# A change to a kernel

A Trainium2 kernel in raw Bass. Each change is traced through the code before it is run; then its result is given, and at the end why.

## The inputs

From the reference program:

~~~python
D_MODEL = 1024
BATCH = 1
SEQ = 256
DEPTH = 2
HEAD_DIM = 64
ROPE_THETA = 10000.0
EPS = 1e-6
SWA_WIDTH = D_MODEL // 2
SWA_Q_HEADS = SWA_WIDTH // HEAD_DIM
SWA_KV_HEADS = SWA_Q_HEADS // 4
SWA_GROUP = SWA_Q_HEADS // SWA_KV_HEADS
WINDOW = 128
BLOCK = 128
DIFF_V_DIM = 2 * HEAD_DIM
DIFF_WIDTH = D_MODEL - SWA_WIDTH
DIFF_HEADS = DIFF_WIDTH // DIFF_V_DIM
MIX_WIDTH = SWA_WIDTH + DIFF_WIDTH
COL_QA = SWA_Q_HEADS * HEAD_DIM
COL_KA = SWA_KV_HEADS * HEAD_DIM
COL_VA = SWA_KV_HEADS * HEAD_DIM
COL_QD = DIFF_HEADS * 2 * HEAD_DIM
COL_KD = DIFF_HEADS * 2 * HEAD_DIM
COL_VD = DIFF_HEADS * DIFF_V_DIM
IN_COLS = COL_QA + COL_KA + COL_VA + COL_QD + COL_KD + COL_VD
SPLITS = [COL_QA, COL_QA + COL_KA, COL_QA + COL_KA + COL_VA,
          COL_QA + COL_KA + COL_VA + COL_QD,
          COL_QA + COL_KA + COL_VA + COL_QD + COL_KD]
D_FF = 3584
N_EXPERTS = 8
TOP_K = 2
MOE_ROWS = 256
N_DENSE = (DEPTH + 1) // 2
N_MOE = DEPTH // 2
N_MOD = 6
def setup_inputs(seed: int = 0) -> dict:
    key = jax.random.key(seed)
    ks = jax.random.split(key, 24)
    f32 = jnp.float32
    nrm = lambda k, shape, s: jax.random.normal(k, shape, f32) * s
    D, F, E = D_MODEL, D_FF, N_EXPERTS
    return {
        "x": nrm(ks[0], (BATCH, SEQ, D), 1.0),
        "c": nrm(ks[1], (BATCH, D), 1.0),
        "positions": jnp.broadcast_to(jnp.arange(SEQ, dtype=jnp.int32)[None, :], (BATCH, SEQ)),
        "ada_w": nrm(ks[2], (DEPTH, D, N_MOD * D), D ** -0.5),
        "ada_b": nrm(ks[3], (DEPTH, N_MOD * D), 0.02),
        "norm_mix_g": 1.0 + nrm(ks[4], (DEPTH, D), 0.02),
        "norm_ffn_g": 1.0 + nrm(ks[5], (DEPTH, D), 0.02),
        "w_in": nrm(ks[6], (DEPTH, D, IN_COLS), D ** -0.5),
        "w_out": nrm(ks[7], (DEPTH, MIX_WIDTH, D), MIX_WIDTH ** -0.5),
        "sink": nrm(ks[8], (DEPTH, SWA_Q_HEADS), 0.5),
        "lam_q1": nrm(ks[9], (DEPTH, HEAD_DIM), 0.1),
        "lam_k1": nrm(ks[10], (DEPTH, HEAD_DIM), 0.1),
        "lam_q2": nrm(ks[11], (DEPTH, HEAD_DIM), 0.1),
        "lam_k2": nrm(ks[12], (DEPTH, HEAD_DIM), 0.1),
        "subln_g": 1.0 + nrm(ks[13], (DEPTH, DIFF_V_DIM), 0.02),
        "ffn_w_gate": nrm(ks[14], (N_DENSE, D, F), D ** -0.5),
        "ffn_w_up": nrm(ks[15], (N_DENSE, D, F), D ** -0.5),
        "ffn_w_down": nrm(ks[16], (N_DENSE, F, D), F ** -0.5),
        "router_w": nrm(ks[17], (N_MOE, D, E), D ** -0.5),
        "moe_w_gate": nrm(ks[18], (N_MOE, E, D, F), D ** -0.5),
        "moe_w_up": nrm(ks[19], (N_MOE, E, D, F), D ** -0.5),
        "moe_w_down": nrm(ks[20], (N_MOE, E, F, D), F ** -0.5),
        "final_g": 1.0 + nrm(ks[21], (D,), 0.02),
    }
def setup_inputs(seed=0):
    import zlib
    import numpy as np
    out = dict(_drawn_inputs(seed))
    spreads = {}
    factors = {'norm_mix_g': 2.72,
     'sink': 64.0,
     'lam_q1': 4.274,
     'lam_q2': 2.974,
     'subln_g': 3.343,
     'final_g': 7.581}
    for name, (base, spread) in spreads.items():
        noise = np.random.default_rng([zlib.crc32(name.encode()), seed]).standard_normal(out[name].shape)
        drawn = base * np.exp(spread * noise) if base else spread * noise
        out[name] = __import__('jax').numpy.asarray(drawn.astype(out[name].dtype))
    for name, factor in factors.items():
        out[name] = (out[name] * factor).astype(out[name].dtype)
    return out
~~~

## The kernel

This version passes the check below. Parts that the changes do not touch are left out, as marked.

~~~python
import math
from contextlib import ExitStack
import numpy as np
import concourse.bass as bass
from concourse import mybir
ALU = mybir.AluOpType
ACT = mybir.ActivationFunctionType
AX_X = mybir.AxisListType.X
F32 = mybir.dt.float32
F32R = mybir.dt.float32r
I32 = mybir.dt.int32
U32 = mybir.dt.uint32
P = 128
D = 1024
SEQ = 256
DEPTH = 2
NT = SEQ // P
KD = D // P
HEAD = 64
HALF = HEAD // 2
EPS = 1e-6
N_WIN = 8
N_DIFF = 4
WIN_WIDTH = 512
IN_COLS = 2304
D_FF = 3584
BLOCK = 512
NB = D_FF // BLOCK
HB = BLOCK // 2
N_EXP = 8
MAX_OVER = 3
N_SLOT = N_EXP + MAX_OVER
# ... lines 33 to 38 left out
PARTS = 6
IN_CHUNKS = 5
# ... lines 41 to 47 left out
IN_PARTS, OUT_PARTS = 2 * IN_CHUNKS, 2 * OUT_CHUNKS
IN_BASE = [0, IN_PARTS + OUT_PARTS + NB * PARTS]
OUT_BASE = [b + IN_PARTS for b in IN_BASE]
FF_BASE = [b + OUT_PARTS for b in OUT_BASE]
UNITS = 16
# ... lines 53 to 58 stand in the diff
    def mark(self, instruction):
        instruction.then_inc(self.sem, 1)
# ... lines 61 to 85 left out
def build(nc, x_in, c_in, positions, inv_freq, ada_w, ada_b, mix_g, ffn_g, w_in, w_out, sink,
# ... lines 87 to 89 left out
    with ExitStack() as ctx:
# ... lines 91 to 95 left out
        def place(name, shape, dtype, at=None):
            words = int(np.prod(shape[1:]))
            size = words * 4
            return nc.alloc_sbuf_tensor_at(name, shape, dtype, offset=region(size) if at is None else at)
        W = place("weights", [P, RING, CH], F32)
        Hg = place("weights_hi", [P, 2, CH], F32R)
        Lg = place("weights_lo", [P, 2, CH], F32R)
        at = region(2 * CH * 4)
        Hd = place("down_hi", [P, CH], F32R, at)
        Ld = place("down_lo", [P, CH], F32R, at + CH * 4)
        qk = place("qk", [P, NT, QK_TILES * P], F32, at)
        qkT = place("qkT", [P, QK_TILES, SEQ], F32, at + NT * QK_TILES * P * 4)
        x = place("x", [P, NT, D], F32)
        xn = place("xn", [P, NT, D], F32)
        hTh = place("hT_hi", [P, KD, SEQ], F32R)
        hTl = place("hT_lo", [P, KD, SEQ], F32R)
        at = region(3 * 512 * 4)
        modrow = place("modrow", [P, 3, 512], F32, at)
# ... lines 114 to 116 left out
        at = at_work = region(17 * 1024)
# ... lines 118 to 122 left out
        tmp = place("tmp", [P, 2, 512], F32, at + 9216)
        PT = place("PT", [P, 2, 4, P], F32, at + 13312)
# ... lines 125 to 129 left out
        arg = place("arg", [P, 2, NT, HALF], F32, at + 16896)
# ... lines 131 to 135 left out
        pick = place("pick", [P, NT, P], F32, at + 12288)
# ... lines 137 to 139 left out
        iota_row = place("iota_row", [P, P], F32)
        ones = place("ones", [P, P], F32)
        before = place("before", [P, P], F32)
# ... lines 143 to 148 left out
        cosF = place("cosF", [P, NT, 2, HALF], F32)
        sinS = place("sinS", [P, NT, 2, HALF], F32)
        sinks = place("sinks", [P, DEPTH * N_WIN], F32)
        negsink = place("negsink", [P, DEPTH * N_WIN], F32)
        lams = place("lams", [P, 2, DEPTH], F32)
        lame = place("lame", [P, 2, DEPTH], F32)
        neglam = place("neglam", [P, DEPTH], F32)
        subgs = place("subgs", [P, DEPTH, P], F32)
        rw = place("rw", [P, KD, N_EXP], F32)
        rwh = place("rwh", [P, KD, N_EXP], F32R)
        rwl = place("rwl", [P, KD, N_EXP], F32R)
        modc = place("modc", [P, DEPTH, 6, KD], F32)
        A = place("A", [P, DEPTH, 2, KD], F32)
        half_neg = place("half_neg", [P, 8], F32)
        ssq = place("ssq", [P, NT], F32)
        ms = place("ms", [P, NT], F32)
        rstd = place("rstd", [P, NT], F32)
        ssq_d = place("ssq_d", [P, NT * N_DIFF], F32)
        ms_d = place("ms_d", [P, NT * N_DIFF], F32)
        rstd_d = place("rstd_d", [P, NT * N_DIFF], F32)
# ... lines 169 to 177 left out
        lg = place("lg", [P, NT, N_EXP], F32)
        mv = place("mv", [P, NT, 8], F32)
        mi = place("mi", [P, NT, 8], U32)
# ... lines 181 to 186 left out
        chosen = place("chosen", [P, NT, N_EXP], F32)
        wtmp = place("wtmp", [P, NT, N_EXP], F32)
        posS = place("posS", [P, NT, N_SLOT + 1], F32)
        wS = place("wS", [P, NT, N_SLOT + 1], F32)
# ... lines 191 to 193 left out
        prod = place("prod", [P, 5, N_EXP], F32)
        posr = place("posr", [P, NT], F32)
        tabf = place("tabf", [P, 2, 4], F32)
        table = place("table", [P, 2, 4], I32)
        done_mark = place("done_mark", [P, 1], F32)
        assert top[0] <= nc.sbuf_usable_end, top[0]
        ps = ctx.enter_context(nc.psum_tensor("ps", [P, 8, 512], F32))
        def sem(name):
            return ctx.enter_context(nc.semaphore(name))
        w_loaded = [sem(f"w_loaded{i}") for i in range(RING)]
        rows_loaded, x_loaded, consts_loaded, late_loaded = sem("rows_loaded"), sem("x_loaded"), sem("consts_loaded"), sem("late_loaded")
        bias_loaded, table_ready = sem("bias_loaded"), sem("table_ready")
        setup_done, vec_silu, vec_ps, vec_cols = sem("setup_done"), sem("vec_silu"), sem("vec_ps"), sem("vec_cols")
        arg_ready, sin_done, lam_dot, lam_exp = sem("arg_ready"), sem("sin_done"), sem("lam_dot"), sem("lam_exp")
        tables_done = sem("tables_done")
        hi_done, lo_done, lop_done, parts_used = sem("hi_done"), sem("lo_done"), sem("lop_done"), sem("parts_used")
        ada_used, mod_ready, cols_ps, cols_ready = sem("ada_used"), sem("mod_ready"), sem("cols_ps"), sem("cols_ready")
        gates_ps, gates_ready = sem("gates_ps"), sem("gates_ready")
        sq_done, ms_done, rstd_done, xn_done = sem("sq_done"), sem("ms_done"), sem("rstd_done"), sem("xn_done")
        tr_ps, tr_copied, tr_hi, tr_lo = sem("tr_ps"), sem("tr_copied"), sem("tr_hi"), sem("tr_lo")
# ... lines 214 to 216 left out
        pt_ps, pt_done, o_ps, o_done = sem("pt_ps"), sem("pt_done"), sem("o_ps"), sem("o_done")
        dsq_done, dms_done, drstd_done, mix_done = sem("dsq_done"), sem("dms_done"), sem("drstd_done"), sem("mix_done")
# ... lines 219 to 225 stand in the diff
            sem("gap_ready"), sem("gap_exp"), sem("chosen_ready"), sem("pos_ps"), sem("routed"))
        pick_ready, gather_ps, xs_ready = sem("pick_ready"), sem("gather_ps"), sem("xs_ready")
        slot_hi, slot_lo, pickw_ready = sem("slot_hi"), sem("slot_lo"), sem("pickw_ready")
        pickT_ps, pickT_ready, y_ready = sem("pickT_ps"), sem("pickT_ready"), sem("y_ready")
        comb_ps, x_added, moe_done = sem("comb_ps"), sem("x_added"), sem("moe_done")
        dve_step, out_ready, out_written = sem("dve_step"), sem("out_ready"), sem("out_written")
# ... lines 232 to 235 left out
        row_loads = [
            (vecrows[0:KD, :], c_in[0].rearrange("(k p) -> k p", p=P)),
            (vecrows[KD:3 * KD, :], mix_g.rearrange("l (k p) -> (l k) p", p=P)),
            (vecrows[3 * KD:5 * KD, :], ffn_g.rearrange("l (k p) -> (l k) p", p=P)),
        ]
# ... lines 241 to 284 left out
        def _(sp):
# ... lines 286 to 319 left out
            def blocks(views, e, base, first):
                gate_v, up_v, down_v = views
                with sp.Fori(0, NB) as j:
# ... lines 323 to 334 left out
                    sp.wait_ge(lo_done, value)
                    sp.wait_ge(lop_done, value)
# ... lines 337 to 342 stand in the diff
            blocks(dense_v, 0, FF_BASE[0], 0)
# ... lines 344 to 348 left out
            with sp.Fori(0, MAX_OVER) as o:
                used = sp.value_load(table[0:1, 1, bass.ds(o, 1)], min_val=0, max_val=1)
# ... lines 351 to 359 stand in the diff
            pool.memset(mask[:], 0.0).then_inc(setup_done, 1)
# ... lines 361 to 384 left out
            def blocks(base, first):
# ... lines 386 to 390 left out
                for i in range(4, PARTS):
                    low_part(base, first + (NB - 1), i)
            def first_parts(base, b):
# ... lines 394 to 401 stand in the diff
                        straight("in", layer, c)
                norm(2 * layer)
# ... lines 404 to 411 stand in the diff
                if layer == 0:
# ... lines 413 to 418 left out
            with pool.Fori(0, MAX_OVER) as o:
                used = pool.value_load(table[0:1, 1, bass.ds(o, 1)], min_val=0, max_val=1)
                with pool.If(used > 0):
                    first_parts(FF_BASE[1], (o + N_EXP) * NB)
                    blocks(FF_BASE[1], (o + N_EXP) * NB)
# ... lines 424 to 431 stand in the diff
                act.dma_start(dst, src).then_inc(bias_loaded, 16)
            for dst, src in const_loads:
                act.dma_start(dst, src, allow_slow_non_contiguous=True).then_inc(consts_loaded, 16)
            act.dma_start(rw[:], router_w[0].rearrange("(k p) e -> p k e", p=P)).then_inc(late_loaded, 16)
# ... lines 436 to 450 stand in the diff
                    act.wait_ge(parts_used, freed)
                act.activation(halves(hslot)[0][:, off:off + n], W[:, wslot, off:off + n],
                               ACT.Copy).then_inc(hi_done, 1)
            def straight(kind, layer, c):
# ... lines 455 to 461 stand in the diff
                for kk in range(KD // 2):
                    act.wait_ge(tr_copied, 4 * n + kk + 1)
                    act.activation(hTh[:, 2 * kk:2 * kk + 2, :],
                                   tmp[:, kk % 2, :].rearrange("p (k n) -> p k n", k=2),
                                   ACT.Copy).then_inc(tr_hi, 1)
            def gates(layer):
                for i in range(4):
                    act.wait_ge(gates_ps, 4 * layer + i + 1)
                    act.activation(gate[:, i // 2, (i % 2) * 512:(i % 2) * 512 + 512], ps[:, 4 + i, :],
                                   ACT.Copy).then_inc(gates_ready, 1)
            def attention(layer):
                for m in range(0, QK_TILES // 2, 2):
                    act.wait_ge(qkT_ps, 7 * layer + m + 1)
# ... lines 475 to 482 stand in the diff
# ... lines 483 to 486 left out
                        if m < 4:
# ... lines 488 to 506 stand in the diff
                     b * per + (loads[i // 2] + per), b * PARTS + (base + i - 5))
# ... lines 508 to 571 left out
            def slot(s, split, follows):
                def turned_rows():
                    act.wait_ge(pickT_ps, s + 1)
                    act.activation(pickT[:], ps[:, 2, 0:NT * P].rearrange("p (t n) -> p t n", t=NT),
                                   ACT.Copy).then_inc(pickT_ready, 1)
# ... lines 577 to 587 stand in the diff
                    straight("in", layer, c)
                straight("out", layer, 0)
                if not layer:
                    act.wait_ge(cols_ps, 1)
# ... lines 592 to 615 stand in the diff
# ... lines 616 to 621 left out
            with act.Fori(0, MAX_OVER) as o:
# ... lines 623 to 629 stand in the diff
            step = Count(dve_step)
            def then(instruction):
                dve.wait_ge(dve_step, step.mark(instruction))
# ... lines 633 to 679 left out
            def mod_round(layer, r):
                dve.wait_ge(ada_used, ADA_CHUNKS * layer + 4 * r + 4)
                dve.wait_ge(bias_loaded, 64 * (1 + layer + (1 if layer and r else 0)))
                dve.tensor_tensor(modrow[:, r, :], ps[:, 2, :], modrow[:, r, :], ALU.add).then_inc(mod_ready, 1)
# ... lines 684 to 690 stand in the diff
                    f = 0 if a == 0 else 1
                    g = KD * (1 + 2 * f + layer)
                    i = dve.scalar_tensor_tensor(out=A[:, layer, f, :], in0=modc[:, layer, 3 * f + 1, :], scalar=1.0,
                                                 in1=vcols[:, g:g + KD], op0=ALU.add, op1=ALU.mult)
# ... lines 695 to 730 stand in the diff
                else:
                    dve.wait_ge(parts_used, IN_BASE[layer] + 2 * c + 2)
# ... lines 733 to 757 left out
                for col, n, to in V_GROUPS[c]:
# ... lines 759 to 765 stand in the diff
# ... lines 766 to 771 left out
                    dve.tensor_tensor(sinkm[:, q, :], sinks[:, h:h + 2], negm[:, q, :],
                                      ALU.add).then_inc(max_done, 1)
                else:
# ... lines 775 to 781 stand in the diff
# ... lines 782 to 784 left out
                else:
                    then(dve.reciprocal(rec[:, q, :], sums[:, q, :]))
                    then(dve.scalar_tensor_tensor(out=nl[:, q:q + 1], in0=sums[:, q, 0:1],
                                                  scalar=rec[:, q, 1:2], in1=neglam[:, layer:layer + 1],
                                                  op0=ALU.mult, op1=ALU.mult))
# ... lines 790 to 796 stand in the diff
                    i = dve.tensor_tensor(dst.rearrange("p (h n) -> p h n", h=2),
# ... lines 798 to 802 left out
            def attention(layer):
# ... lines 804 to 807 left out
                for i in range(UNITS + 3):
                    if i < UNITS:
                        maxima(layer, i)
                    if 1 <= i <= UNITS:
# ... lines 812 to 832 stand in the diff
# ... lines 833 to 846 left out
            def blocks(base, first, nu, split=True, follows=False, summed=None, earlier=None, later=None,
# ... lines 848 to 896 left out
                with dve.Fori(0, NB - 2) as j:
# ... lines 898 to 917 stand in the diff
# ... lines 918 to 926 left out
                for t in range(NT):
                    then(dve.tensor_scalar(wtmp[:, t, :], oh[:, t, 0, :], w12[:, 0, t:t + 1], None, ALU.mult))
                    then(dve.scalar_tensor_tensor(out=wS[:, t, 0:N_EXP], in0=oh[:, t, 1, :], scalar=w12[:, 1, t:t + 1],
# ... lines 930 to 938 stand in the diff
                    then(dve.tensor_tensor(rank[:, e + 1:e + 2], rank[:, e:e + 1], over[:, e:e + 1], ALU.add))
# ... lines 940 to 954 left out
# ... lines 955 to 968 stand in the diff
            def gated_output(n):
                dve.wait_ge(parts_used, n * (NB * PARTS) + FF_BASE[1])
                for h in range(2):
# ... lines 972 to 983 stand in the diff
                    picks(pick, s + 1, False).then_inc(pick_ready, 1)
                    picks(pickw, s, True).then_inc(pickw_ready, 1)
# ... lines 986 to 996 left out
            for layer in range(DEPTH):
# ... lines 998 to 1009 left out
                for c in range(IN_CHUNKS):
# ... lines 1011 to 1014 left out
                    elif c + 2 == IN_CHUNKS:
# ... lines 1016 to 1021 stand in the diff
                dve.wait_ge(x_mixed, 4 * layer + 4)
# ... lines 1023 to 1034 stand in the diff
            slot(0, True, True, True)
            with dve.Fori(0, N_EXP - 2) as s:
# ... lines 1037 to 1039 left out
            with dve.Fori(0, MAX_OVER) as o:
                used = dve.value_load(table[0:1, 1, bass.ds(o, 1)], min_val=0, max_val=1)
                with dve.If(used > 0):
# ... lines 1043 to 1051 stand in the diff
        def _(pe):
# ... lines 1053 to 1065 left out
            def mod_columns(n):
                rounds = ((0,), (1, 2, 0), (1, 2))[n]
# ... lines 1068 to 1074 stand in the diff
                for i, chunk in enumerate((4, 5, 10, 11)):
                    g, r = chunk % 4, chunk // 4
                    pe.matmul(ps[:, 4 + i, :], ones[32 * g:32 * g + 1, :], modrow[32 * g:32 * g + 1, r, :],
                              start=True, stop=True).then_inc(gates_ps, 1)
# ... lines 1079 to 1120 left out
            def attention(layer):
# ... lines 1122 to 1131 left out
                pe.wait_ge(qkT_even, 4 * layer + 4)
# ... lines 1133 to 1139 stand in the diff
                            if m < 4:
# ... lines 1141 to 1144 left out
                            mm = pe.matmul(ps[:, 4 + 2 * par + h, 0:SEQ], qkT[rows, q_tile, t * P:t * P + P],
# ... lines 1146 to 1152 stand in the diff
                        for n in range(4 if m < 4 else 2):
                            mm = pe.transpose(ps[:, 3, n * P:n * P + P],
# ... lines 1155 to 1161 stand in the diff
                        for h in range(2 if m < 4 else 1):
# ... lines 1163 to 1167 left out
                        mm.then_inc(o_ps, 1)
# ... lines 1169 to 1176 stand in the diff
                cols = slice(half * HB, half * HB + HB)
# ... lines 1178 to 1189 left out
            def turn(i, nu, b):
                pe.wait_ge(act_done, b * nu + (U0[nu] + i + 1))
# ... lines 1192 to 1198 stand in the diff
                    pe.wait_ge(at_lo, b * nu + (U0[nu] + i + 1))
                    if i % (nu // 2) == 0:
                        wait_part(b * PARTS + (base + 4 + half))
                for n in ns:
                    k = 2 * half + n
                    for h in range(2):
                        cols = slice(512 * h, 512 * h + 512)
                        mm = three(ps[:, 2 * t + h, :], aTh[:, i % 2, n, :], aTl[:, i % 2, n, :],
# ... lines 1207 to 1212 stand in the diff
                        rows()
# ... lines 1214 to 1222 left out
                    if is_first and summed:
# ... lines 1224 to 1230 stand in the diff
                    one(first + (j + 1), False, False)
# ... lines 1232 to 1287 left out
            for layer in range(DEPTH):
# ... lines 1289 to 1295 left out
                for c in range(IN_CHUNKS):
# ... lines 1297 to 1303 stand in the diff
                pe.wait_ge(xn_done, 4 * layer + 4)
# ... lines 1305 to 1338 left out
~~~

## The check

Each version is built for the chip and then run in the instruction-level simulator with its race detector on. The run must end, and the outputs must be finite and agree with the reference within bounds. A version can fail by a data race, a semaphore race, a deadlock, NaN or inf, wrong values, a read of memory that it has not written, or a refusal by the build. The simulator fills memory that was never written with NaN and refuses most reads of bytes that still belong to an earlier tile. The race detector takes semaphore waits and drains, with what follows from them, as order. Queue order serves between TensorE's matmuls and transposes, except in the row-tile case below; on another engine it does not order a compute instruction's write after an earlier compute instruction's read, whatever the distance. It also counts as data races, when nothing orders them, two engines on one PSUM bank and 32-partition quadrant, reads included; two matmuls from different row tiles of one tiling mode into one bank and quadrant; and two Pool instructions in which different Q7 cores both read or both write the same 16 partitions, the cores being counted from each operand's start partition. A wait on an engine's compute instruction covers its earlier compute instructions. Most reads of SBUF or PSUM bytes last written under another tensor's name are refused, padding included.

## Change 1, to the kernel above

~~~diff
--- before.py
+++ after.py
@@ -53,6 +53,10 @@
 ROPE_GROUPS = [[(0, 8, 0)], [(0, 2, 4), (256, 4, 6)], [(0, 8, 8)], [(0, 4, 12)], []]
 V_GROUPS = [[], [(128, 128, 0)], [], [(256, 256, 128)], [(0, 256, 384)]]
 QK_TILES = 14
+def pair(i):
+    return (i + 4) % 8
+def tiles_of(n):
+    return (1, 0) if n == 2 * DEPTH else (0, 1)
 class Count:
     def __init__(self, sem):
         self.sem, self.n = sem, 0
@@ -219,7 +223,7 @@
         wo_ps, x_mixed = sem("wo_ps"), sem("x_mixed")
         gu_ps, silu_done, act_done = sem("gu_ps"), sem("silu_done"), sem("act_done")
         at_ps, at_hi, at_lo = sem("at_ps"), sem("at_hi"), sem("at_lo")
-        x_ffn = sem("x_ffn")
+        x_ffn, tile_ps = sem("x_ffn"), sem("tile_ps")
         rw_hi, rw_lo, logit_ps, logits_copied = (
             sem("rw_hi"), sem("rw_lo"), sem("logit_ps"), sem("logits_copied"))
         gap_ready, gap_exp, chosen_ready, pos_ps, routed = (
@@ -337,6 +341,8 @@
                     src = down_v[bass.ds(e, 1), bass.ds(j, 1), :, :, :]
                     sp.dma_start(W[:, 2, :].rearrange("p (k n) -> p k n", n=D),
                                  src.rearrange("a b p k n -> p (a b k) n")).then_inc(w_loaded[2], 16)
+            for dst, src in row_loads:
+                sp.dma_start(dst, src).then_inc(rows_loaded, 16)
             ada([(0, n) for n in range(ADA_FIRST)])
             mixer(0)
             sp.wait_ge(ada_used, ADA_CHUNKS + ADA_FIRST)
@@ -351,9 +357,10 @@
                 with sp.If(used > 0):
                     e = sp.value_load(table[0:1, 0, bass.ds(o, 1)], min_val=0, max_val=N_EXP - 1)
                     blocks(moe_v, e, FF_BASE[1], (o + N_EXP) * NB)
-            sp.wait_ge(out_ready, NT)
-            sp.dma_start(out[0].rearrange("(t p) n -> p t n", p=P), xn[:]).then_inc(out_written, 16)
-            sp.wait_ge(out_written, 16)
+            for i, t in enumerate(tiles_of(2 * DEPTH)):
+                sp.wait_ge(out_ready, i + 1)
+                sp.dma_start(out[0, t * P:t * P + P, :], xn[:, t, :]).then_inc(out_written, 16)
+            sp.wait_ge(out_written, 16 * NT)
         @block.gpsimd
         def _(pool):
             pool.memset(ident[:], 0.0).then_inc(setup_done, 1)
@@ -394,8 +401,10 @@
                 for i in range(4):
                     low_part(base, b, i)
             def norm(n):
-                pool.wait_ge(ms_done, n + 1)
-                pool.tensor_tensor(rstd[:], ms[:], half_neg[:, 0:NT], ALU.pow).then_inc(rstd_done, 1)
+                for i, t in enumerate(tiles_of(n)):
+                    pool.wait_ge(ms_done, NT * n + i + 1)
+                    pool.tensor_tensor(rstd[:, t:t + 1], ms[:, t:t + 1], half_neg[:, 0:1], ALU.pow).then_inc(
+                        rstd_done, 1)
             for layer in range(DEPTH):
                 if layer:
                     for c in range(2):
@@ -404,8 +413,11 @@
                 for c in range(0 if not layer else 2, IN_CHUNKS):
                     straight("in", layer, c)
                 straight("out", layer, 0)
-                pool.wait_ge(dms_done, layer + 1)
-                pool.tensor_tensor(rstd_d[:], ms_d[:], half_neg[:], ALU.pow).then_inc(drstd_done, 1)
+                for t in range(NT):
+                    pool.wait_ge(dms_done, NT * layer + t + 1)
+                    four = slice(N_DIFF * t, N_DIFF * t + N_DIFF)
+                    pool.tensor_tensor(rstd_d[:, four], ms_d[:, four], half_neg[:, four],
+                                       ALU.pow).then_inc(drstd_done, 1)
                 straight("out", layer, 1)
                 first_parts(FF_BASE[layer], 0)
                 norm(2 * layer + 1)
@@ -424,8 +436,6 @@
             norm(4)
         @block.scalar
         def _(act):
-            for dst, src in row_loads:
-                act.dma_start(dst, src).then_inc(rows_loaded, 16)
             for t in range(NT):
                 act.dma_start(x[:, t, :], x_in[0, t * P:t * P + P, :]).then_inc(x_loaded, 16)
             for dst, src in bias_loads(0, slice(0, 3)):
@@ -436,15 +446,6 @@
             act.dma_start(fing[:], final_g.partition_broadcast(P)).then_inc(late_loaded, 16)
             act.wait_ge(rows_loaded, 16 * len(row_loads))
             act.activation(vecrows[0:KD, :], vecrows[0:KD, :], ACT.Silu).then_inc(vec_silu, 1)
-            act.wait_ge(x_loaded, 16 * NT)
-            for t in range(NT):
-                act.activation(xn[:, t, :], x[:, t, :], ACT.Square, accum_out=ssq[:, t:t + 1]).then_inc(sq_done, 1)
-            act.wait_ge(arg_ready, 1)
-            act.activation(cosF[:, :, 0, :], arg[:, 1], ACT.Sin).then_inc(sin_done, 1)
-            act.activation(cosF[:, :, 1, :], arg[:, 1], ACT.Sin).then_inc(sin_done, 1)
-            act.activation(sinS[:, :, 1, :], arg[:, 0], ACT.Sin).then_inc(sin_done, 1)
-            act.wait_ge(lam_dot, 1)
-            act.activation(lame[:], lams[:], ACT.Exp).then_inc(lam_exp, 1)
             def high(q, wslot, hslot, off, n, loaded, freed):
                 act.wait_ge(w_loaded[wslot], loaded)
                 if not isinstance(freed, int) or freed > 0:
@@ -455,7 +456,10 @@
                 for q, wslot, hslot, off, n, freed in straight_parts(kind, layer, c):
                     high(q, wslot, hslot, off, n, plan[(kind, layer, c)][2], freed)
             def square(n):
-                for t in range(NT):
+                done, first, step = ((x_loaded, 16 * NT, 0), (x_mixed, 3, 1), (x_ffn, 2, 2), (x_mixed, 7, 1),
+                                     (moe_done, 1, 1))[n]
+                for i, t in enumerate(tiles_of(n)):
+                    act.wait_ge(done, first + i * step)
                     act.activation(xn[:, t, :], x[:, t, :], ACT.Square,
                                    accum_out=ssq[:, t:t + 1]).then_inc(sq_done, 1)
             def split_transposed(n):
@@ -475,8 +479,15 @@
                     act.activation(qkT[:, 2 * m:2 * m + 2, :], ps[:, 2, :].rearrange("p (m n) -> p m n", m=2),
                                    ACT.Copy).then_inc(qkT_even, 1)
                 for i in range(UNITS + 2):
+                    if i % 8 == 0 and i:
+                        t = i // 8 - 1
+                        act.wait_ge(o_done, UNITS * layer + 8 * t + 4)
+                        for h in range(N_DIFF):
+                            at = WIN_WIDTH + h * P
+                            act.activation(qk[:, t, h * P:h * P + P], xn[:, t, at:at + P], ACT.Square,
+                                           accum_out=ssq_d[:, N_DIFF * t + h:N_DIFF * t + h + 1]).then_inc(dsq_done, 1)
                     if i < UNITS:
-                        u, par, q, m = UNITS * layer + i, i % 2, i % 4, i % 8
+                        u, par, q, m = UNITS * layer + i, i % 2, i % 4, pair(i)
                         act.wait_ge(max_done, u + 1)
                         if i >= 2:
                             act.wait_ge(pt_ps, u - 1)
@@ -488,19 +499,13 @@
                             e = act.activation(sinke[:, q, :], sinkm[:, q, :], ACT.Exp)
                         e.then_inc(exp_done, 1)
                     if i >= 2:
-                        u, par, m = UNITS * layer + i - 2, i % 2, (i - 2) % 8
+                        u, par, m = UNITS * layer + i - 2, i % 2, pair(i - 2)
                         n = 4 if m < 4 else 2
                         act.wait_ge(pt_ps, u + 1)
                         if i >= 4:
                             act.wait_ge(o_ps, u - 1)
                         act.activation(PT[:, par, 0:n, :], ps[:, 3, 0:n * P].rearrange("p (k n) -> p k n", k=n),
                                        ACT.Copy).then_inc(pt_done, 1)
-                for t in range(NT):
-                    for h in range(N_DIFF):
-                        act.wait_ge(o_done, UNITS * layer + 8 * t + 8)
-                        act.activation(tmp[:, t, h * P:h * P + P], xn[:, t, WIN_WIDTH + h * P:WIN_WIDTH + h * P + P],
-                                       ACT.Square,
-                                       accum_out=ssq_d[:, N_DIFF * t + h:N_DIFF * t + h + 1]).then_inc(dsq_done, 1)
             def high_part(base, loads, b, i):
                 per = 32 if i < 4 else 16
                 high(None, i // 2, i // 2, (i % 2) * PART, PART,
@@ -577,11 +582,17 @@
                     act.wait_ge(slot_lo, s + 1)
                 blocks(FF_BASE[1], s * NB, plan["experts"], 2, split, follows,
                        turned_rows, lambda: gathered(s + 2), input_high)
+            square(0)
+            act.wait_ge(arg_ready, 1)
+            act.activation(cosF[:, :, 0, :], arg[:, 1], ACT.Sin).then_inc(sin_done, 1)
+            act.activation(cosF[:, :, 1, :], arg[:, 1], ACT.Sin).then_inc(sin_done, 1)
+            act.activation(sinS[:, :, 1, :], arg[:, 0], ACT.Sin).then_inc(sin_done, 1)
+            act.wait_ge(lam_dot, 1)
+            act.activation(lame[:], lams[:], ACT.Exp).then_inc(lam_exp, 1)
             for layer in range(DEPTH):
                 if layer:
                     for c in range(2):
                         straight("in", layer, c)
-                    act.wait_ge(x_ffn, 4)
                     square(2 * layer)
                 split_transposed(3 * layer)
                 for c in range(0 if not layer else 2, IN_CHUNKS):
@@ -592,24 +603,23 @@
                     for dst, src in bias_loads(1, slice(0, 1)):
                         act.dma_start(dst, src).then_inc(bias_loaded, 16)
                 attention(layer)
+                split_transposed(3 * layer + 1)
                 gates(layer)
                 if not layer:
+                    act.wait_ge(late_loaded, 32)
+                    act.activation(rwh[:], rw[:], ACT.Copy).then_inc(rw_hi, 1)
                     act.wait_ge(cols_ps, 2)
                     for dst, src in bias_loads(1, slice(1, 3)):
                         act.dma_start(dst, src).then_inc(bias_loaded, 16)
-                split_transposed(3 * layer + 1)
                 straight("out", layer, 1)
                 act.wait_ge(parts_used, OUT_BASE[layer])
                 for i in range(4):
                     high_part(FF_BASE[layer], plan["experts" if layer else "dense"], 0, i)
-                act.wait_ge(x_mixed, 4 * layer + 4)
                 square(2 * layer + 1)
                 split_transposed(3 * layer + 2)
                 if not layer:
                     blocks(FF_BASE[0], 0, plan["dense"], 4)
                 else:
-                    act.wait_ge(late_loaded, 32)
-                    act.activation(rwh[:], rw[:], ACT.Copy).then_inc(rw_hi, 1)
                     act.wait_ge(gap_ready, 1)
                     act.activation(edl[:], dlt[:], ACT.Exp).then_inc(gap_exp, 1)
             gathered(1)
@@ -623,7 +633,6 @@
                 used = act.value_load(table[0:1, 1, bass.ds(o, 1)], min_val=0, max_val=1)
                 with act.If(used > 0):
                     slot(o + N_EXP, False, False)
-            act.wait_ge(moe_done, 1)
             square(4)
         @block.vector
         def _(dve):
@@ -684,7 +693,7 @@
             def mod_columns(n):
                 dve.wait_ge(cols_ps, n + 1)
                 for layer, (a, b) in NEW_KINDS[n]:
-                    i = dve.tensor_copy(modc[:, layer, a:b], ps[:, 3, KD * a:KD * b].rearrange(
+                    i = dve.tensor_copy(modc[:, layer, a:b], ps[:, 0, KD * a:KD * b].rearrange(
                         "p (a k) -> p a k", a=b - a))
                 then(i)
                 for layer, (a, b) in NEW_KINDS[n]:
@@ -695,36 +704,40 @@
                 i.then_inc(cols_ready, 1)
                 dve.wait_ge(cols_ready, n + 1)
             def normalise(n):
-                dve.wait_ge(sq_done, 2 * n + 2)
-                dve.tensor_scalar(ms[:], ssq[:], 1.0 / D, EPS, ALU.mult, ALU.add).then_inc(ms_done, 1)
-                dve.wait_ge(rstd_done, n + 1)
-                if n < 4:
-                    for t in range(NT):
+                for i, t in enumerate(tiles_of(n)):
+                    dve.wait_ge(sq_done, NT * n + i + 1)
+                    dve.tensor_scalar(ms[:, t:t + 1], ssq[:, t:t + 1], 1.0 / D, EPS, ALU.mult,
+                                      ALU.add).then_inc(ms_done, 1)
+                for i, t in enumerate(tiles_of(n)):
+                    dve.wait_ge(rstd_done, NT * n + i + 1)
+                    if n < 4:
                         dve.tensor_scalar(xn[:, t, :], x[:, t, :], rstd[:, t:t + 1], None, ALU.mult).then_inc(xn_done, 1)
-                else:
-                    for t in range(NT):
+                    else:
                         dve.scalar_tensor_tensor(out=xn[:, t, :], in0=x[:, t, :], scalar=rstd[:, t:t + 1],
                                                  in1=fing[:], op0=ALU.mult, op1=ALU.mult).then_inc(out_ready, 1)
             def split_transposed(n, f):
-                for kk in range(KD // 2):
-                    dve.wait_ge(tr_ps, 4 * n + kk + 1)
-                    if kk >= 2:
-                        dve.wait_ge(tr_hi, 4 * n + kk - 1)
-                        dve.wait_ge(tr_lo, 4 * n + kk - 1)
-                    if f is None:
-                        i = dve.tensor_copy(tmp[:, kk % 2, :], ps[:, 2 + kk % 2, :])
-                    else:
-                        for h in range(2):
-                            k = 2 * kk + h
-                            i = dve.tensor_scalar(tmp[:, kk % 2, h * SEQ:h * SEQ + SEQ],
-                                                  ps[:, 2 + kk % 2, h * SEQ:h * SEQ + SEQ],
-                                                  A[:, n // 3, f, k:k + 1], modc[:, n // 3, 3 * f, k:k + 1],
-                                                  ALU.mult, ALU.add)
-                    i.then_inc(tr_copied, 1)
-                    dve.wait_ge(tr_hi, 4 * n + kk + 1)
-                    dve.tensor_tensor(hTl[:, 2 * kk:2 * kk + 2, :],
-                                      tmp[:, kk % 2, :].rearrange("p (k n) -> p k n", k=2),
-                                      hTh[:, 2 * kk:2 * kk + 2, :].bitcast(F32), ALU.subtract).then_inc(tr_lo, 1)
+                for kk in range(KD // 2 + 1):
+                    if kk < KD // 2:
+                        dve.wait_ge(tr_ps, 4 * n + kk + 1)
+                        if kk >= 2:
+                            dve.wait_ge(tr_hi, 4 * n + kk - 1)
+                            dve.wait_ge(tr_lo, 4 * n + kk - 1)
+                        if f is None:
+                            i = dve.tensor_copy(tmp[:, kk % 2, :], ps[:, 2 + kk % 2, :])
+                        else:
+                            for h in range(2):
+                                k = 2 * kk + h
+                                i = dve.tensor_scalar(tmp[:, kk % 2, h * SEQ:h * SEQ + SEQ],
+                                                      ps[:, 2 + kk % 2, h * SEQ:h * SEQ + SEQ],
+                                                      A[:, n // 3, f, k:k + 1], modc[:, n // 3, 3 * f, k:k + 1],
+                                                      ALU.mult, ALU.add)
+                        i.then_inc(tr_copied, 1)
+                    if kk:
+                        kp = kk - 1
+                        dve.wait_ge(tr_hi, 4 * n + kp + 1)
+                        dve.tensor_tensor(hTl[:, 2 * kp:2 * kp + 2, :],
+                                          tmp[:, kp % 2, :].rearrange("p (k n) -> p k n", k=2),
+                                          hTh[:, 2 * kp:2 * kp + 2, :].bitcast(F32), ALU.subtract).then_inc(tr_lo, 1)
             def rope(layer, c, t):
                 if t == 0:
                     dve.wait_ge(proj_ps, IN_CHUNKS * layer + c + 1)
@@ -759,7 +772,7 @@
                     last = dve.tensor_copy(v[:, t, to:to + n], bank[:, col:col + n])
                 last.then_inc(rope_done, 1)
             def maxima(layer, i):
-                u, par, q, m, t = UNITS * layer + i, i % 2, i % 4, i % 8, i // 8
+                u, par, q, m, t = UNITS * layer + i, i % 2, i % 4, pair(i), i // 8
                 dve.wait_ge(s_ps, u + 1)
                 raw = ps[:, 4 + 2 * par:6 + 2 * par, 0:SEQ]
                 if m < 4:
@@ -775,7 +788,7 @@
                     then(dve.reduce_max(mx[:, q, :], raw, AX_X))
                     dve.tensor_scalar(negm[:, q, :], mx[:, q, :], -SCALE, None, ALU.mult).then_inc(max_done, 1)
             def probabilities(layer, i):
-                u, par, q, m = UNITS * layer + i, i % 2, i % 4, i % 8
+                u, par, q, m = UNITS * layer + i, i % 2, i % 4, pair(i)
                 dve.wait_ge(exp_done, u + 1)
                 if u >= 4:
                     dve.wait_ge(o_done, u - 3)
@@ -790,7 +803,7 @@
                     dve.scalar_tensor_tensor(out=E[:, par, 0, :], in0=E[:, par, 1, :], scalar=nl[:, q:q + 1],
                                              in1=E[:, par, 0, :], op0=ALU.mult, op1=ALU.add).then_inc(probs_done, 1)
             def head_out(layer, i):
-                u, par, q, m, t = UNITS * layer + i, i % 2, i % 4, i % 8, i // 8
+                u, par, q, m, t = UNITS * layer + i, i % 2, i % 4, pair(i), i // 8
                 dve.wait_ge(o_ps, u + 1)
                 dst = xn[:, t, m * P:m * P + P]
                 if m < 4:
@@ -812,21 +825,26 @@
                         probabilities(layer, i - 1)
                     if i >= 3:
                         head_out(layer, i - 3)
+                    if i % 8 == 1 and i > 1:
+                        t = i // 8 - 1
+                        dve.wait_ge(dsq_done, N_DIFF * (NT * layer + t + 1))
+                        four = slice(N_DIFF * t, N_DIFF * t + N_DIFF)
+                        dve.tensor_scalar(ms_d[:, four], ssq_d[:, four], 1.0 / P, EPS, ALU.mult,
+                                          ALU.add).then_inc(dms_done, 1)
+                    if i % 8 == 2 and i > 2:
+                        t = i // 8 - 1
+                        dve.wait_ge(drstd_done, NT * layer + t + 1)
+                        for h in range(N_DIFF):
+                            o = xn[:, t, WIN_WIDTH + h * P:WIN_WIDTH + h * P + P]
+                            n = N_DIFF * t + h
+                            dve.scalar_tensor_tensor(out=o, in0=o, scalar=rstd_d[:, n:n + 1],
+                                                     in1=subgs[:, layer, :], op0=ALU.mult,
+                                                     op1=ALU.mult).then_inc(mix_done, 1)
                     for k, (of, n) in enumerate(ADA_LATER[layer]):
                         if n % 4 == 3 and ADA_STEP[k] + 1 == i:
                             mod_round(of, n // 4)
-                dve.wait_ge(dsq_done, NT * N_DIFF * (layer + 1))
-                dve.tensor_scalar(ms_d[:], ssq_d[:], 1.0 / P, EPS, ALU.mult, ALU.add).then_inc(dms_done, 1)
                 if ADA_STEP[len(ADA_LATER[layer]) - 1] == UNITS + 2:
                     mod_round(ADA_LATER[layer][-1][0], ADA_LATER[layer][-1][1] // 4)
-                mod_columns(layer + 1)
-                dve.wait_ge(drstd_done, layer + 1)
-                for t in range(NT):
-                    for h in range(N_DIFF):
-                        o = xn[:, t, WIN_WIDTH + h * P:WIN_WIDTH + h * P + P]
-                        n = N_DIFF * t + h
-                        dve.scalar_tensor_tensor(out=o, in0=o, scalar=rstd_d[:, n:n + 1], in1=subgs[:, layer, :],
-                                                 op0=ALU.mult, op1=ALU.mult).then_inc(mix_done, 1)
             def mixed(layer):
                 low_part(FF_BASE[layer], 0, 0)
                 low_part(FF_BASE[layer], 0, 1)
@@ -898,20 +916,34 @@
                     one(first + (j + 1), False, False)
                 one(first + (NB - 1), False, True)
             def dense_out():
-                dve.wait_ge(parts_used, FF_BASE[0] + NB * PARTS)
                 for t in range(NT):
+                    if t == 0:
+                        dve.wait_ge(tile_ps, 1)
+                    else:
+                        dve.wait_ge(parts_used, FF_BASE[0] + NB * PARTS)
                     for h in range(2):
                         cols = slice(512 * h, 512 * h + 512)
                         then(dve.tensor_tensor(tmp[:, h, :], ps[:, 2 * t + h, :], gate[:, 1, cols], ALU.mult))
                         dve.tensor_tensor(x[:, t, cols], x[:, t, cols], tmp[:, h, :], ALU.add).then_inc(x_ffn, 1)
+            def picks(dst, s, weighted):
+                for t in range(NT):
+                    if weighted:
+                        i = dve.tensor_scalar(dst[:, t, :], iota_row[:], posS[:, t, bass.ds(s, 1)],
+                                              wS[:, t, bass.ds(s, 1)], ALU.is_equal, ALU.mult)
+                    else:
+                        i = dve.tensor_scalar(dst[:, t, :], iota_row[:], posS[:, t, bass.ds(s, 1)], None, ALU.is_equal)
+                return i
             def route():
                 dve.wait_ge(logit_ps, 1)
                 dve.tensor_copy(lgT[:], ps[0:N_EXP, 4, 0:SEQ]).then_inc(logits_copied, 1)
                 dve.wait_ge(logit_ps, 2)
                 then(dve.tensor_copy(lg[:], ps[:, 6, 0:NT * N_EXP].rearrange("p (t e) -> p t e", t=NT)))
                 for t in range(NT):
-                    then(dve.max(mv[:, t, :], lg[:, t, :]))
-                    then(dve.max_index(mi[:, t, :], mv[:, t, :], lg[:, t, :]))
+                    i = dve.max(mv[:, t, :], lg[:, t, :])
+                then(i)
+                for t in range(NT):
+                    i = dve.max_index(mi[:, t, :], mv[:, t, :], lg[:, t, :])
+                then(i)
                 then(dve.tensor_copy(mf[:], mi[:]))
                 dve.tensor_tensor(dlt[:], mv[:, :, 1], mv[:, :, 0], ALU.subtract).then_inc(gap_ready, 1)
                 for t in range(NT):
@@ -930,9 +962,11 @@
                                                   in1=wtmp[:, t, :], op0=ALU.mult, op1=ALU.add))
                 dve.wait_ge(pos_ps, 1)
                 for t in range(NT):
-                    then(dve.scalar_tensor_tensor(out=wtmp[:, t, :], in0=ps[:, 5, t * N_EXP:t * N_EXP + N_EXP],
-                                                  scalar=1.0, in1=chosen[:, t, :], op0=ALU.add, op1=ALU.mult))
-                    then(dve.tensor_scalar(posS[:, t, 0:N_EXP], wtmp[:, t, :], -1.0, None, ALU.add))
+                    i = dve.scalar_tensor_tensor(out=wtmp[:, t, :], in0=ps[:, 5, t * N_EXP:t * N_EXP + N_EXP],
+                                                 scalar=1.0, in1=chosen[:, t, :], op0=ALU.add, op1=ALU.mult)
+                then(i)
+                then(dve.tensor_scalar(posS[:, :, 0:N_EXP], wtmp[:], -1.0, None, ALU.add))
+                picks(pick, 0, False).then_inc(pick_ready, 1)
                 then(dve.tensor_scalar(over[:], ps[:, 5, 2 * N_EXP:3 * N_EXP], float(P), None, ALU.is_gt))
                 then(dve.memset(rank[:, 0:1], 0.0))
                 for e in range(N_EXP):
@@ -955,14 +989,6 @@
                 dve.memset(posS[:, :, N_SLOT:], -1.0)
                 then(dve.memset(wS[:, :, N_SLOT:], 0.0))
                 dve.tensor_copy(table[:], tabf[:]).then_inc(table_ready, 1)
-            def picks(dst, s, weighted):
-                for t in range(NT):
-                    if weighted:
-                        i = dve.tensor_scalar(dst[:, t, :], iota_row[:], posS[:, t, bass.ds(s, 1)],
-                                              wS[:, t, bass.ds(s, 1)], ALU.is_equal, ALU.mult)
-                    else:
-                        i = dve.tensor_scalar(dst[:, t, :], iota_row[:], posS[:, t, bass.ds(s, 1)], None, ALU.is_equal)
-                return i
             def input_low():
                 dve.tensor_tensor(hTl[:, :, 0:P], xsT[:], hTh[:, :, 0:P].bitcast(F32),
                                   ALU.subtract).then_inc(slot_lo, 1)
@@ -972,12 +998,15 @@
                     i = dve.tensor_tensor(ysb[:, 512 * h:512 * h + 512], ps[:, h, :],
                                           gate[:, 1, 512 * h:512 * h + 512], ALU.mult)
                 i.then_inc(y_ready, 1)
-            def add_to_x(n):
+            def add_to_x(n, marks=False):
                 for i in range(4):
                     t, cols = 1 - i // 2, slice(512 * (i % 2), 512 * (i % 2) + 512)
                     dve.wait_ge(comb_ps, n * 4 + (i - 3))
                     dve.wait_ge(x_added, n * 4)
                     dve.tensor_tensor(x[:, t, cols], x[:, t, cols], ps[:, i, :], ALU.add).then_inc(x_added, 1)
+                    if marks and i % 2:
+                        then(dve.memset(done_mark[:], 0.0))
+                        dve.memset(done_mark[:], 0.0).then_inc(moe_done, 1)
             def slot(s, first, split, follows):
                 def next_rows():
                     dve.wait_ge(gather_ps, s + 1)
@@ -1016,6 +1045,7 @@
                         straight("out", layer, 0)
                 attention(layer)
                 split_transposed(3 * layer + 1, None)
+                mod_columns(layer + 1)
                 straight("out", layer, 1)
                 dve.wait_ge(gates_ready, 4 * layer + 4)
                 mixed(layer)
@@ -1023,12 +1053,11 @@
                 normalise(2 * layer + 1)
                 split_transposed(3 * layer + 2, 1)
                 if not layer:
+                    dve.wait_ge(rw_hi, 1)
+                    dve.tensor_tensor(rwl[:], rw[:], rwh[:].bitcast(F32), ALU.subtract).then_inc(rw_lo, 1)
                     blocks(FF_BASE[0], 0, 4)
                 else:
-                    dve.wait_ge(rw_hi, 1)
-                    dve.tensor_tensor(rwl[:], rw[:], rwh[:].bitcast(F32), ALU.subtract).then_inc(rw_lo, 1)
                     route()
-            picks(pick, 0, False).then_inc(pick_ready, 1)
             dve.memset(done_mark[:], 0.0).then_inc(x_added, 4)
             dve.wait_ge(slot_hi, 1)
             input_low()
@@ -1043,9 +1072,7 @@
                     slot(o + N_EXP, False, False, False)
             extra = dve.value_load(table[0:1, 1, MAX_OVER:MAX_OVER + 1], min_val=0, max_val=MAX_OVER)
             gated_output(extra + N_EXP)
-            add_to_x(extra + N_EXP)
-            dve.memset(done_mark[:], 0.0).then_inc(moe_done, 1)
-            dve.wait_ge(moe_done, 1)
+            add_to_x(extra + N_EXP, marks=True)
             dve.wait_ge(late_loaded, 32)
             normalise(4)
         @block.tensor
@@ -1068,7 +1095,7 @@
                 pe.wait_ge(mod_ready, (1, 4, 6)[n])
                 for r in rounds:
                     for i in range(4):
-                        mm = pe.matmul(ps[:, 3, 16 * r + i:16 * r + i + 13:4], modrow[:, r, i * P:i * P + P],
+                        mm = pe.matmul(ps[:, 0, 16 * r + i:16 * r + i + 13:4], modrow[:, r, i * P:i * P + P],
                                        ident[:, 0:P:32], start=True, stop=True)
                 mm.then_inc(cols_ps, 1)
             def gates(layer):
@@ -1133,7 +1160,7 @@
                 pe.wait_ge(qkT_odd, 3 * layer + 3)
                 for i in range(UNITS + 3):
                     if i < UNITS:
-                        u, par, m, t = UNITS * layer + i, i % 2, i % 8, i // 8
+                        u, par, m, t = UNITS * layer + i, i % 2, pair(i), i // 8
                         if i >= 2:
                             pe.wait_ge(exp_done, u - 1)
                         for h in range(2):
@@ -1146,7 +1173,7 @@
                                            qkT[rows, k_tile, :], start=True, stop=True)
                         mm.then_inc(s_ps, 1)
                     if 2 <= i <= UNITS + 1:
-                        u, par, m = UNITS * layer + i - 2, i % 2, (i - 2) % 8
+                        u, par, m = UNITS * layer + i - 2, i % 2, pair(i - 2)
                         pe.wait_ge(probs_done, u + 1)
                         if i >= 3:
                             pe.wait_ge(pt_done, u)
@@ -1155,7 +1182,7 @@
                                               E[:, par, n // 2, (n % 2) * P:(n % 2) * P + P], ident[:])
                         mm.then_inc(pt_ps, 1)
                     if i >= 3:
-                        u, par, m = UNITS * layer + i - 3, (i - 3) % 2, (i - 3) % 8
+                        u, par, m = UNITS * layer + i - 3, (i - 3) % 2, pair(i - 3)
                         pe.wait_ge(pt_done, u + 1)
                         if i >= 5:
                             pe.wait_ge(o_done, u - 1)
@@ -1169,8 +1196,6 @@
                     for k, (of, n) in enumerate(ADA_LATER[layer]):
                         if ADA_STEP[k] == i:
                             ada_chunk(of, n)
-                mod_columns(layer + 1)
-                gates(layer)
             def gate_up(i, nu, ks, base, b, is_first):
                 half, t = (i // 2, i % 2) if nu == 4 else (i, 0)
                 tok = slice(t * P, t * P + P)
@@ -1192,7 +1217,7 @@
                 for n in range(2):
                     mm = pe.transpose(ps[:, 6 + i % 2, n * P:n * P + P], act_sb[:, i % 2, n * P:n * P + P], ident[:])
                 mm.then_inc(at_ps, 1)
-            def down(i, nu, ns, base, b, is_first):
+            def down(i, nu, ns, base, b, is_first, is_last=False):
                 half, t = (i // 2, i % 2) if nu == 4 else (i, 0)
                 if 0 in ns:
                     pe.wait_ge(at_hi, b * nu + (U0[nu] + i + 1))
@@ -1207,6 +1232,8 @@
                                    hd_ff[0][:, k, cols], hd_ff[1][:, k, cols], is_first and k == 0, False)
                 if i == nu - 1 or (i == nu - 2 and ns == ((1,) if nu == 2 else (0,))):
                     mm.then_inc(parts_used, 1)
+                elif is_last and i == nu - 2:
+                    mm.then_inc(tile_ps, 1)
             def blocks(base, first, nu, summed=None, rows=None, gathering=None):
                 def one(b, is_first, is_last):
                     if is_last and rows:
@@ -1224,7 +1251,7 @@
                         summed()
                     down(nu - 2, nu, (0,), base, b, is_first)
                     turn(nu - 1, nu, b)
-                    down(nu - 2, nu, (1,), base, b, is_first)
+                    down(nu - 2, nu, (1,), base, b, is_first, is_last)
                     down(nu - 1, nu, (0, 1), base, b, is_first)
                 one(first + 0, True, False)
                 with pe.Fori(0, NB - 2) as j:
@@ -1297,7 +1324,10 @@
                     project("in", layer, c, 3 * layer)
                 attention(layer)
                 pe.wait_ge(mix_done, NT * N_DIFF * (layer + 1))
+                pe.wait_ge(o_done, UNITS * (layer + 1))
                 transpose_all(3 * layer + 1)
+                mod_columns(layer + 1)
+                gates(layer)
                 pe.wait_ge(gates_ready, 4 * layer + 4)
                 for c in range(OUT_CHUNKS):
                     project("out", layer, c, 3 * layer + 1)
~~~

### Trace

1. Hunks in order.
 - `pair(i)`, `tiles_of(n)`: unit order and tile order.
 - `tile_ps`: new semaphore.
 - SP: issues `row_loads`; the output goes out per tile.
 - Pool: `norm` per tile; `rstd_d` per four columns.
 - ACT: loses `row_loads`; `square` waits per tile; diff-head squares move inside attention and write `qk` instead of `tmp`; the transpose split goes before `gates`; `rwh` moves to layer 0.
 - DVE: `mod_columns` reads bank 0, not 3; `normalise` per tile; `split_transposed` staggered; `ms_d` and the `mix_done` scaling move inside attention; `dense_out` waits on `tile_ps`; `route` drops some waits and writes `pick` early; `add_to_x` marks `moe_done` twice.
 - PE: `mod_columns` in bank 0; it and `gates` move after `transpose_all(3 * layer + 1)`; `down` increments `tile_ps`.

2. Unit order. pair(0..7) = 4,5,6,7,0,1,2,3, so differential heads come first. ACT at i=8 waits for `o_done` 16L+4. `head_out(3)` runs at DVE i=6 and needs `o_ps` 4, PE i=6, which needs `pt_done` 4, ACT i=5. Nothing there needs ACT i=8. At i=16 the value is 16L+12, from unit 11 at DVE i=14. No cycle.

3. Is `qk` free as scratch? ACT waits for `qkT_ps` up to 7L+7 (m=6), so the transposes out of `qk` have finished. The squares write 512 of 1792 columns per tile. `Hd` aliases those bytes, but its parts are written behind `dsq_done` and `mix_done`. No later read uses these bytes under the wrong name. Closed.

4. Statistics. DVE i=9 waits for `dsq_done` 4(2L+1), i=17 for 4(2L+2). i=10 and i=18 wait for `drstd_done` 2L+1 and 2L+2. Pool waits for `dms_done` 2L+1, 2L+2 after `straight("out", layer, 0)`, whose ACT high halves precede attention. i=1 and i=2 are excluded. The loop ends at i=18, so both tiles are handled, 8 `mix_done` per layer. `half_neg` has 8 columns.

5. `split_transposed` on DVE. At kk=2 it needs `tr_lo` 4n+1, given at kk=1 for kp=0. At kk=3 it needs 4n+2, given at kk=2. The tail kk=4 gives 4n+4. Each subtract waits for `tr_hi`, itself after `tr_copied`. No hang, and `tmp` slots are reused only after both readers.

6. Tile norms. `square` values: x_mixed 3,4 and 7,8; x_ffn 2,4; moe_done 1,2. `sq_done`, `ms_done`, `rstd_done` reach 2n+1, 2n+2 alike on three engines. The final order (1, 0) matches `t = 1 - i // 2`. SP takes tile 1 at `out_ready` 1, and `out_written` reaches 32. Consistent.

7. `dense_out`. With nu=4, `down(2, 4, (0,))` increments `parts_used`; `down(2, 4, (1,), is_last)` takes the `elif` and increments `tile_ps` after tile 0's last matmul. DVE reads banks 0 and 1 while PE writes 2 and 3. Whether `tmp` at +9216 aliases `aTh` depends on unseen lines. With nu=2 the first condition holds, so `tile_ps` stays 1.

8. Route. Both `max` calls write separate slices before one `then`; likewise `wtmp`. `pick` follows a `then` on `posS`. `over` still reads bank 5 after `pick_ready`; the gather's banks are left out.

9. `add_to_x(marks=True)`: the second `then(memset)` follows the memset with `moe_done` on the same bytes, a DVE write after a write with no read between. The stated detector rule names only a write after a read on this engine, so this is a minor doubt.

10. PE moves. Old PE order: attention, `mod_columns(layer + 1)` with `pe.wait_ge(mod_ready, (1, 4, 6)[n])`, `gates`, then the transposes. New order: wait for `mix_done`, `o_done`, `transpose_all`, and only then the `mod_ready` wait. Does anything else keep bank 2 safe? `mod_round` reads `ps[:, 2, :]`, and `split_transposed` on DVE shows transposes landing in `ps[:, 2 + kk % 2, :]`, bank 2 first.

11. DVE order at the end of attention, i=18: `head_out(15)` (`o_done` 16(L+1)), the four scalings for t=1 (last `mix_done`), then the in-loop `mod_round` if a step is 17. After the loop comes `if ADA_STEP[len(ADA_LATER[layer]) - 1] == UNITS + 2:` with `mod_round`. In the old text this branch stood ahead of all `mix_done` increments. Now both values that PE awaits are reached before it.

12. Is the late round live? Layer 0 must bring `mod_ready` from 1 to 4, three rounds, 12 chunks over PE steps 0..18. The explicit branch for step 18 handles a last chunk in PE's last trip. The values of `ADA_STEP` are left out, as is the body of `transpose_all`. Were the last step 17 or 18, DVE would read bank 2 while PE, released by the last `mix_done`, transposes `xn` into bank 2. The Trainium skill's PSUM page makes TensorE writing and VectorE reading one bank and quadrant together a collision. The new `o_done` wait does not cover it.

13. `mod_columns` in bank 0: `o_done` frees attention's banks. DVE reads it after `cols_ps`; PE then waits only for `gates_ready`, from ACT. That wait suits an out projection in banks 4 to 7, where `gates` writes; its banks are unseen. `bias_loads(1, slice(1, 3))` follows `gates_ps` and `cols_ps` 2, so `modrow` is safe.

14. Weighing. Counts and values agree, and no deadlock shows. The strongest fault is the lost `mod_ready` order ahead of `transpose_all`: bank 2 read by the last `mod_round` against PE's first transposes in layer 0. It depends on the last ada step, which the special branch suggests is 18. The forecast is a data race, with real doubt because the schedule list is unseen.

Verdict before the run: it fails with a data race (chance of passing: 42 in 100).

### Result

The version failed with a data race.

~~~text
PsumBankConflict: PSUM bank conflict (core 0): DVE READ(ps) and the earlier PE WRITE(ps) both use PSUM bank 2, partitions 0-31, and nothing orders them: the earlier instruction is PE instruction #549 and engine DVE is only synchronized with PE instructions through #545.
Prior Instruction I-4942 :  PE Matmult out=[dt.float32@ps_set+1408:[[4096, 128], [1, 128]]] in=[dt.float32@ident_85_set:[[128, 128], [1, 128]], dt.float32@xn_57_set+1152:[[2048, 128], [1, 128]]] start_tensor_calc=True stop_tensor_calc=True is_transpose=True tile_size=(128, 128) tile_position=(0, 0)  update:S[tr_ps]++1
Current Instruction I-2707 : DVE TensorTensor wait:S[bias_loaded]>=128 out=[dt.float32@modrow_60_set:[[1536, 128], [1, 512]]] in=[dt.float32@ps_set+1024:[[4096, 128], [1, 512]], dt.float32@modrow_60_set:[[1536, 128], [1, 512]]] op=AluOpType.add  update:S[mod_ready]++1
~~~

## Trying a fix

Step 12 found it: PE #549, incrementing `tr_ps`, writes bank 2 while layer 1's round 0 in `mod_round` reads it (`bias_loaded` >= 128 gives that round); DVE's order reaches only #545. PE needs `mod_ready` before `transpose_all(3 * layer + 1)`; the patch waits for it in both layers: 4, then 6.

~~~diff
--- before.py
+++ after.py
@@ -1326,4 +1326,5 @@
                 pe.wait_ge(mix_done, NT * N_DIFF * (layer + 1))
                 pe.wait_ge(o_done, UNITS * (layer + 1))
+                pe.wait_ge(mod_ready, (4, 6)[layer])
                 transpose_all(3 * layer + 1)
                 mod_columns(layer + 1)
~~~

`mod_ready` 4 and 6 are the counts that `mod_columns(layer + 1)` already awaits, and DVE reaches them before `split_transposed`, so the earlier wait cannot close a cycle. It puts the last bank 2 read before the first transpose. Faults hidden behind this one remain possible: `dense_out` writing `tmp` over unseen operands, the out projection against the bank 0 read, or the repeated `done_mark` writes. Passing is somewhat more likely than not. Chance of passing: 69 in 100.

The patched version failed with a data race.

~~~text
RaceCondition: Single-core race (core 0)
WRITE(done_mark_144) without proper synchronization with prior op WRITE(done_mark_144) which is DVE instruction #1435, but this WRITE is only synchronized with DVE instructions through #1434.
Prior Instruction I-4217 : DVE Memset wait:S[dve_step]>=213 out=[dt.float32@done_mark_144_set:[[1, 128], [1, 1]]] mode=Const constant=0  update:S[moe_done]++1
Current Instruction I-4226 : DVE Memset out=[dt.float32@done_mark_144_set:[[1, 128], [1, 1]]] mode=Const constant=0  update:S[dve_step]++1
~~~

### A second try, on top of the first

The bank 2 conflict is gone, so the first try's cause and patch held; a second fault that it hid now shows. `add_to_x(extra + N_EXP, marks=True)` marks twice. At i=1 a memset of `done_mark`, awaited by `then`, precedes the memset that increments `moe_done`, DVE #1435. No DVE wait follows on that increment. At i=3 the next `then(dve.memset(done_mark[:], 0.0))` writes the same element, ordered only through #1434. Its own `dve_step` wait comes after it, too late. Step 9 noticed the pair but treated it as minor; the detector demands order between these DVE writes. The added `if marks and i % 2:` branch set it off. The later marking memset needs `moe_done` at least 1 first, which also covers all earlier DVE work.

~~~diff
--- before.py
+++ after.py
@@ -1005,4 +1005,6 @@
                     dve.wait_ge(x_added, n * 4)
                     dve.tensor_tensor(x[:, t, cols], x[:, t, cols], ps[:, i, :], ALU.add).then_inc(x_added, 1)
+                    if marks and i == 3:
+                        dve.wait_ge(moe_done, 1)
                     if marks and i % 2:
                         then(dve.memset(done_mark[:], 0.0))
~~~

The first mark is issued before this wait on the same engine and has no wait on later work, so the wait ends. The second `moe_done` increment is ordered after the wait, and the counts stay 1 and 2 for ACT's `square(4)`. Each `done_mark` write then follows an ordered earlier one. Only the per-tile final norm and output remain after it, and their counts agree; a fault there is the main remaining risk. Chance of passing: 88 in 100.

The patched version passed the check.

The runs confirm both cures in the simulator; the patched version was not run on a chip. The `mod_ready` wait and the `moe_done` wait put real order before the second access. The second try said that the `moe_done` wait covers all earlier DVE work, but it covers that work only through the first mark; the adds at i = 2 and i = 3 are covered by the `dve_step` wait in `then`. The transposes again follow the last `mod_round`, while `mod_columns` and `gates` stay behind them. That round could instead be issued before tile 1's `mix_done` scalings, which no run tried. No run tested the count 6 in layer 1 alone, where the need rests on left-out lists.

## Why change 1 failed

The deciding rule, in the check and in the Trainium skill's page "PSUM — Partial Sum Buffer", is that two engines on one bank and quadrant need an order. Before the change, `mod_columns(layer + 1)` at the end of PE's `attention` supplied it: its `pe.wait_ge(mod_ready, (1, 4, 6)[n])` stood ahead of the transposes. PE's `mix_done` wait supplied it too, because DVE then issued its scalings after the last `mod_round`. The change lost both.

The skill reports a TensorE write against a VectorE read raising `PSUM_COLLISION` with wrong data, so a chip run is open to harm; overwritten chunk sums would also spoil `modrow`.

The second fault shows that the detector also wants order between two DVE writes to the same bytes. Before the change `done_mark` was written once for `moe_done`, after waits on `x_added` that covered its only printed earlier write. Every printed write of `done_mark` stores 0.0, so the stored value could not differ, and the second wait meets the detector's rule without changing an output.

The trace in hindsight. The forecast was right: steps 10 to 12 hold and decided it. Step 12 rested on the left-out `ADA_STEP` and `transpose_all`; the first message settles both as far as needed.

Step 9 found the second fault but weighed it wrongly: it took the rule about a write after a read as the whole rule, called the pair "a minor doubt", and the run refused it.

Step 7's placements of `tmp` and `aTh`, step 8's gather banks and step 13's output-projection banks rested on left-out lines. The patched version passed with those parts unchanged, so the check found no fault in them.

To carry over. When a helper that contains a wait is moved later on its engine, or a signal is moved ahead of an access that it used to cover, list every bank that the old order guarded, and check that some order still separates the two engines' accesses, reads included, to each bank and quadrant. When an engine other than TensorE writes the same bytes again, check that some wait or an explicit drain ahead of the later write covers the earlier one, even if both store the same value.
